# A change to a kernel

A Trainium2 kernel in raw Bass. Each change is traced through the code before it is run; then its result is given, and at the end why.

## The inputs

From the reference program:

~~~python
D_MODEL = 1024
BATCH = 1
SEQ = 512
DEPTH = 2
GRID_W = 64
Q_BLOCK = 128
N_BRANCHES = 4
BRANCH_WIDTH = 256
A_Q_HEADS = 4
A_KV_HEADS = 2
A_HEAD_DIM = 64
ROPE_THETA = 10000.0
SSM_HEADS = 4
SSM_HEAD_DIM = 64
SSM_GROUPS = 2
SSM_STATE = 128
SSM_CONV = 5
SSM_CHUNK = 128
DIFF_HEADS = 4
DIFF_QK_DIM = 32
DIFF_V_DIM = 64
REL_BUCKETS = 32
REL_MAX_DIST = 128
SGU_GROUPS = 4
SGU_GROUP_DIM = 64
SGU_CHUNK = 128
N_EXPERTS = 16
EC_CAPACITY = 2
D_FF_EXPERT = 1024
PLE_DIM = 256
EPS = 1e-6
IN_SIZES = (
    A_Q_HEADS * A_HEAD_DIM, A_KV_HEADS * A_HEAD_DIM, A_KV_HEADS * A_HEAD_DIM,
    SSM_HEADS * SSM_HEAD_DIM, SSM_HEADS * SSM_HEAD_DIM,
    SSM_GROUPS * SSM_STATE, SSM_GROUPS * SSM_STATE, SSM_HEADS, SSM_HEADS,
    DIFF_HEADS * 2 * DIFF_QK_DIM, DIFF_HEADS * 2 * DIFF_QK_DIM, DIFF_HEADS * DIFF_V_DIM,
    2 * SGU_GROUPS * SGU_GROUP_DIM,
)
IN_WIDTH = sum(IN_SIZES)
CONV_CH = SSM_HEADS * SSM_HEAD_DIM + 2 * SSM_GROUPS * SSM_STATE
HEAD_DIM = 64
BLOCK = 128
def setup_inputs(seed=0):
    out = dict(first_inputs(seed))
    for name, value in second_inputs(seed + 1).items():
        if name != "x":
            out[name + "_2"] = value
    return out
def setup_inputs(seed=0):
    import zlib
    import numpy as np
    out = dict(_drawn_inputs(seed))
    spreads = {}
    factors = {'g_qnorm': 8.0,
     'g_knorm': 8.0,
     'd_skip': 3.976,
     'g_sgu': 2.807,
     'b_spatial': 2.767,
     'g_ple': 4.825,
     'norm_g_2': 8.0,
     'b_ada_2': 6.608,
     'sinks_2': 64.0,
     'w_br_a_2': 2.898,
     'w_br_b_2': 2.775}
    for name, (base, spread) in spreads.items():
        noise = np.random.default_rng([zlib.crc32(name.encode()), seed]).standard_normal(out[name].shape)
        drawn = base * np.exp(spread * noise) if base else spread * noise
        out[name] = __import__('jax').numpy.asarray(drawn.astype(out[name].dtype))
    for name, factor in factors.items():
        out[name] = (out[name] * factor).astype(out[name].dtype)
    return out
~~~

## The kernel

This version passes the check below. Parts that the changes do not touch are left out, as marked.

~~~python
from contextlib import ExitStack
import math
import numpy as np
import concourse.bass as bass
from concourse import mybir
F32 = mybir.dt.float32
F32R = mybir.dt.float32r
ACT = mybir.ActivationFunctionType
ALU = mybir.AluOpType
AX_X = mybir.AxisListType.X
P = 128
S = 512
NT = S // P
D = 1024
KD = D // P
# ... lines 16 to 28 left out
SIGNALS = [
    "inputs_loaded", "stored", "vector_step", "scalar_step",
    "squares_ready", "var_ready", "root_ready", "rstd_ready", "scaled_by_vector", "scaled_by_scalar",
    "turned", "turned_taken_scalar",
# ... lines 33 to 36 left out
    "hi_ready", "lo_ready", "landed_0", "landed_1", "side_landed",
# ... lines 38 to 60 left out
def mixer_kernel(nc, a, out):
    with ExitStack() as ctx:
# ... lines 63 to 66 left out
        X = sb("residual", [P, NT, D])
# ... lines 68 to 80 left out
        Zr = sb("projected", [P, NT * IN1])
# ... lines 82 to 90 left out
        T = sb("work", [P, 6144])
# ... lines 92 to 96 left out
        PS = ctx.enter_context(nc.psum_tensor("ps", [P, 8, 512], F32))
        ident, ones = consts[:, 0:P], consts[:, P:2 * P]
# ... lines 99 to 106 left out
        p_T = T[:, 4096:5120].rearrange("p (k n) -> p k n", k=2)
        ple_side = T[:, 5120:6144].rearrange("p (k n) -> p k n", k=2)
        def ple_side_w(l, c):
            return a["w_ple"][l, :, c * 512:(c + 1) * 512].rearrange("(k p) n -> p k n", p=P)
        U = Zr[:, 0:NT * D].rearrange("p (t d) -> p t d", t=NT)
        bias_tiles = R[:, 4096:4096 + 4 * 896].rearrange("p (h c) -> p h c", h=4)
        skew = nc.dram_tensor("skew_scratch", (4, P * 1025), F32, kind="Internal").ap()
        bias_rows = nc.dram_tensor("bias_scratch", (4, 1024), F32, kind="Internal").ap()
        x_saved = nc.dram_tensor("residual_scratch", (S, D), F32, kind="Internal").ap()
        gate_saved = nc.dram_tensor("gate_scratch", (DEPTH, D), F32, kind="Internal").ap()
        modulation_saved = nc.dram_tensor("modulation_scratch", (DEPTH, P, 16), F32, kind="Internal").ap()
        def z_view(width):
            return Zr[:, 0:NT * width].rearrange("p (t d) -> p t d", t=NT)
        def load_constants():
            s = signals.stage()
            onehot, rel = T[0:32, 0:1024], small[0:32, 0:4]
            rows = T[0:4, 2048:3072].rearrange("p (b n) -> p b n", b=2)
            with nc.Block() as block:
                @block.sync
                def _(e):
                    e.dma_start(rel, a["rel_bias"]).then_inc(s["inputs_loaded"], 16)
                    e.dma_start(onehot, a["c_onehot"]).then_inc(s["inputs_loaded"], 16)
                    e.dma_start(X[:, :, :], a["x"][0, :, :].rearrange("(t p) d -> p t d", p=P)).then_inc(s["landed_0"], 16)
                    e.dma_start(consts[:, :], a["c_mats"]).then_inc(s["landed_0"], 16)
                    e.wait_ge(s["stage_b"], 2)
                    e.dma_start(bias_rows.rearrange("h (b n) -> h b n", b=2), rows).then_inc(s["stored"], 16)
                    e.wait_ge(s["stored"], 16)
                    e.wait_ge(s["landed_0"], 32)
                @block.tensor
                def _(e):
                    e.wait_ge(s["inputs_loaded"], 32)
                    for c in range(2):
                        e.matmul(PS[0:4, c, :], rel, onehot[:, c * 512:(c + 1) * 512], start=True, stop=True).then_inc(s["stage_c"], 1)
                @block.scalar
                def _(e):
                    for c in range(2):
                        e.wait_ge(s["stage_c"], c + 1)
                        e.activation(rows[:, c, :], PS[0:4, c, :], ACT.Copy).then_inc(s["stage_b"], 1)
        def turn_tensor(e, s, jobs, free):
            for j, srcs in enumerate(jobs):
                if j >= 4:
                    e.wait_ge(s[free], j - 3)
                for t, src in enumerate(srcs):
                    n = src.shape[-1]
                    ins = e.transpose(PS[0:n, j % 4, t * P:(t + 1) * P], src, ident)
                ins.then_inc(s["turned"], 1)
        turned = T[:, 1024:3072].rearrange("p (b n) -> p b n", b=4)
        def turn_to_float32(e, s, n, scale_col=None, bias_col=None):
            for j in range(n):
                e.wait_ge(s["turned"], j + 1)
                if j >= 4:
                    e.wait_ge(s["lo_ready"], j - 3)
                dst, src = turned[:, j % 4, :], PS[:, j % 4, :]
                if scale_col is None:
                    ins = e.activation(dst, src, ACT.Copy)
                elif bias_col is None:
                    ins = e.activation(dst, src, ACT.Copy, scale=scale_col[:, j:j + 1])
                else:
                    ins = e.activation(dst, src, ACT.Identity, scale=scale_col[:, j:j + 1], bias=bias_col[:, j:j + 1])
                ins.then_inc(s["turned_taken_scalar"], 1)
        def scaled_hi(e, s, n, scale_col):
            for j in range(n):
                e.wait_ge(s["turned"], j + 1)
                e.activation(T_hi[:, j, :], PS[:, j % 4, :], ACT.Copy, scale=scale_col[:, j:j + 1]).then_inc(s["turned_taken_scalar"], 1)
        def scaled_lo(e, s, n, scale_col):
            for j in range(n):
                e.wait_ge(s["turned_taken_scalar"], j + 1)
                e.scalar_tensor_tensor(T_lo[:, j, :], PS[:, j % 4, :], scale_col[:, j:j + 1], T_hi[:, j, :].bitcast(F32), ALU.mult, ALU.subtract).then_inc(s["lo_ready"], 1)
        def split_turned(e, s, n):
            for j in range(n):
                e.wait_ge(s["turned_taken_scalar"], j + 1)
                e.tensor_copy(T_hi[:, j, :], turned[:, j % 4, :]).then_inc(s["hi_ready"], 1)
                e.wait_ge(s["hi_ready"], j + 1)
                e.tensor_tensor(T_lo[:, j, :], turned[:, j % 4, :], T_hi[:, j, :].bitcast(F32), ALU.subtract).then_inc(s["lo_ready"], 1)
        def exact_products(e, dst, t, slot, kh, width, halves=2):
            w_hi = W_hi[:, slot, 0:4 * width].rearrange("p (k n) -> p k n", k=4)
            w_lo = W_lo[:, slot, 0:4 * width].rearrange("p (k n) -> p k n", k=4)
            for k in range(4):
                for m, (x, w) in enumerate(((T_hi, w_hi), (T_hi, w_lo), (T_lo, w_hi))):
                    ins = e.matmul(dst, x[:, 4 * kh + k, t * P:(t + 1) * P], w[:, k, :],
                                   start=kh == 0 and k == 0 and m == 0, stop=kh == halves - 1 and k == 3 and m == 2)
            return ins
        def norm_stage(loads, scale_col, bias_col=None, experts_of=None, save=False, slabs=None, ple=None):
# ... lines 190 to 195 stand in the diff
                    signals.zero_other(e)
                    if experts_of is not None or slabs is not None:
                        e.sem_clear(range(slot_loaded[0].num, slot_loaded[-1].num + 1))
                    for dst, src in loads:
                        e.dma_start(dst, src).then_inc(s["inputs_loaded"], 16)
                    if save:
                        e.dma_start(x_saved.rearrange("(t p) d -> p t d", p=P), X[:, :, :]).then_inc(s["stored"], 16)
                    if slabs is not None:
                        for q in range(3):
                            e.dma_start(ring_land[:, q, :], slabs(q)).then_inc(slot_loaded[q] if q else s["slab_landed_0"], 16)
                    if experts_of is not None:
                        for v in range(6):
                            load_expert_weights(e, experts_of, 0, v)
                    if loads:
                        e.wait_ge(s["inputs_loaded"], 16 * len(loads))
                    if save:
                        e.wait_ge(s["stored"], 16)
                @block.scalar
                def _(e):
                    st = Tally()
                    e.activation(root, ident[:, 0:4], ACT.Sqrt).then_inc(s["scalar_step"], st.add("scalar_step"))
                    for t in range(2):
                        e.wait_ge(s[st.name], st.value)
                        e.activation(junk, X[:, t, :], ACT.Square, accum_out=ssq[:, t:t + 1]).then_inc(s["scalar_step"], st.add("scalar_step"))
                    e.wait_ge(s[st.name], st.value)
# ... lines 221 to 229 stand in the diff
                        e.wait_ge(slot_loaded[0], EXPERT_LOADS + 16)
                        e.activation(W_hi[:, 0, :], landing[:, 0, :], ACT.Copy).then_inc(s["slab_hi"], 1)
                    if bias_col is None:
                        scaled_hi(e, s, KD, scale_col)
                    else:
                        turn_to_float32(e, s, KD, scale_col, bias_col)
                    if slabs is not None:
                        e.wait_ge(s["slab_landed_0"], 16)
                        e.activation(ring_hi[:, 0, :], ring_land[:, 0, :], ACT.Copy).then_inc(s["slab_hi"], 1)
                @block.vector
                def _(e):
                    st = Tally()
                    for t in range(2, NT):
                        if t > 2:
                            e.wait_ge(s[st.name], st.value)
                        e.tensor_tensor_reduce(squares, X[:, t, :], X[:, t, :], 1.0, 0.0, ALU.mult, ALU.add, ssq[:, t:t + 1]).then_inc(s["vector_step"], st.add("vector_step"))
                    e.wait_ge(s[st.name], st.value)
                    e.wait_ge(s["squares_ready"], 1)
                    e.tensor_scalar(var, ssq, 1.0 / D, EPS, ALU.mult, ALU.add).then_inc(s["var_ready"], 1)
# ... lines 249 to 256 stand in the diff
                        split_turned(e, s, KD)
                    if ple is not None:
                        e.wait_ge(s["slab_hi"], 1)
                        e.tensor_tensor(W_lo[:, 0, :], landing[:, 0, :], W_hi[:, 0, :].bitcast(F32), ALU.subtract).then_inc(s["slab_lo"], 1)
                    if slabs is not None:
                        e.wait_ge(s["slab_hi"], 1)
                        e.tensor_tensor(ring_lo[:, 0, :], ring_land[:, 0, :], ring_hi[:, 0, :].bitcast(F32), ALU.subtract).then_inc(s["slab_lo"], 1)
                @block.tensor
                def _(e):
                    if ple is not None:
                        e.wait_ge(slot_loaded[2], EXPERT_LOADS + 32)
# ... lines 268 to 276 stand in the diff
        def split_lo(e, s, kh, width):
            n = 4 * width
            e.tensor_tensor(W_lo[:, kh, 0:n], landing[:, kh, 0:n], W_hi[:, kh, 0:n].bitcast(F32), ALU.subtract).then_inc(s["lo_ready"], 1)
        def land(e, s, kh, src, width):
            e.dma_start(landing[:, kh, 0:4 * width].rearrange("p (k n) -> p k n", k=4), src.rearrange("(k p) n -> p k n", p=P)).then_inc(s[f"landed_{kh}"], 16)
        def rope_tile(e, s, st, step, x, heads, parts, table, t, tmp_a, tmp_b):
            n = 64 // parts // 2
            cos, sin = table[:, 0, t, :], table[:, 1, t, :]
            ta = tmp_a.rearrange("p (h d) -> p h d", h=heads)
            xv = x.rearrange("p h (a b n) -> p h a b n", a=parts, b=2)
            tv = tmp_b.rearrange("p (h a b n) -> p h a b n", h=heads, a=parts, b=2)
            sv = sin.rearrange("p (a b n) -> p a b n", a=parts, b=2)
            e.tensor_tensor(ta, x, cos.unsqueeze(1).to_broadcast([P, heads, 64]), ALU.mult).then_inc(s[step], st.add(step))
            for b in range(2):
                e.tensor_tensor(tv[:, :, :, b, :], xv[:, :, :, 1 - b, :], sv[:, :, b, :].unsqueeze(1).to_broadcast([P, heads, parts, n]), ALU.mult).then_inc(s[step], st.add(step))
            e.wait_ge(s[st.name], st.value)
            e.tensor_tensor(x, ta, tmp_b.rearrange("p (h d) -> p h d", h=heads), ALU.add).then_inc(s[step], st.add(step))
        x_pad = R[:, 0:6 * 516].rearrange("p (c n) -> p c n", c=6)
        xc = R[:, 4096:7168].rearrange("p (c n) -> p c n", c=6)
        dt_land = R[:, 7168:7232]
        dt_hi = nc.alloc_sbuf_tensor_at("dt_hi", [P, KD, 8], F32R, offset=branches_at + 4 * 7232)
        dt_lo = nc.alloc_sbuf_tensor_at("dt_lo", [P, KD, 8], F32R, offset=branches_at + 4 * 7296)
        FRONT_SLABS = 11
        def front_stage(l):
            s = signals.stage()
            Z = z_view(IN1)
            decay = X[:, :, :].rearrange("p t d -> p (t d)").rearrange("p (d t h n) -> p d t h n", d=2, t=NT, h=4)
            xw = R[:, 0:2048].rearrange("p (d t n) -> p d t n", d=2, t=NT)
            prev = R[:, 2048:4096].rearrange("p (d t n) -> p d t n", d=2, t=NT)
            th = T[:, 0:1024].rearrange("p (b n) -> p b n", b=2)
            Y = T[:, 0:1024].rearrange("p (t n) -> p t n", t=NT)
            spread = T[:, 1024:3072].rearrange("p (b h n) -> p b h n", b=4, h=4)
            zs = T[:, 1024:2048].rearrange("p (t n) -> p t n", t=NT)
            off = T[:, 2048:3072].rearrange("p (b n) -> p b n", b=4)
            ssm_row, dskip, gain = T[:, 3072:3332], T[:, 3072:3076], T[:, 3076:3332]
            junk, tmp = T[:, 3332:3588], T[:, 3588:3844]
            tok = T[:, 4096:6144].rearrange("p (t n) -> p t n", t=NT)
            dt_T = Z[0:8, 0, Z_XBC:Z_XBC + 512]
            dt_taken = s["relu_used"]
            cwb = small[:, 0:36]
            cw = cwb.rearrange("p (c k) -> p c k", c=6)
            dt_row, dtb, alog, ea = small[:, 40:56], small[:, 40:48], small[:, 48:56], small[:, 56:64]
            dtx = small[:, 64:96].rearrange("p (t c) -> p t c", t=NT)
            sp = small[:, 96:128].rearrange("p (t c) -> p t c", t=NT)
            dta = small[:, 160:192].rearrange("p (t c) -> p t c", t=NT)
            delta = small[:, 512:544].rearrange("p (t c) -> p t c", t=NT)
            acs = small[:, 544:576].rearrange("p (d t h) -> p d t h", d=2, t=NT)
            r_last = small[:, 576:608].rearrange("p (d t h) -> p d t h", d=2, t=NT)
            to_end = small[:, 608:640].rearrange("p (d t h) -> p d t h", d=2, t=NT)
            ssq, var, root, rstd = (small[:, 8 * i + 328:8 * i + 332] for i in range(4))
            Xf = X[:, :, :].rearrange("p t d -> p (t d)")
            places = [R[:, D * n:D * (n + 1)] for n in range(6)] + [Xf[:, D * n:D * (n + 1)] for n in range(4)]
            c_row, c_tanh = T[:, 4096:5120], T[:, 5120:6144]
            ada, b_ada, g_ada = small[:, 352:376], small[:, 376:400], small[:, 400:408]
            ada_landed = [s["landed_0"], s["landed_1"]]
            ada_groups = [(g, range(5 * g, min(5 * g + 5, 24))) for g in range(5)]
            landed = [s["slab_landed_0"], s["slab_landed_1"], s["slab_landed_2"]]
            pairs = [(d, t) for d in range(2) for t in range(NT)]
            state_bank = (6, 7, 4, 5)
            def by_channel(q):
                return q < 3 or q >= 9
            def first_step(q):
                return 2 * q if q < 3 else 6 + 4 * (q - 3) if q < 9 else 30 + 2 * (q - 9)
            def last_step(q):
                return first_step(q) + (1 if by_channel(q) else 3)
            def tile_of(q, n):
                return 2 * q + n if q < 3 else 6 + 4 * ((q - 3) // 2) + n if q < 9 else 18 + 2 * (q - 9) + n
            def step_of_tile(o):
                return o if o < 6 else 10 + 8 * ((o - 6) // 4) + (o - 6) % 4 if o < 18 else o + 12
            def h4(ap):
                return ap.rearrange("p (h n) -> p h n", h=4)
            def spread_h(ap):
                return ap.unsqueeze(2).to_broadcast([P, 4, 64])
            with nc.Block() as block:
                @block.sync
                def _(e):
                    signals.zero_other(e)
                    e.dma_start(cwb, a["conv_wb"][l, :, :]).then_inc(s["inputs_loaded"], 16)
                    e.dma_start(dt_row, a["dt_row"][l, :].partition_broadcast(P)).then_inc(s["inputs_loaded"], 16)
                    e.dma_start(ssm_row, a["ssm_row"][l, :].partition_broadcast(P)).then_inc(s["inputs_loaded"], 16)
# ... lines 357 to 391 left out
                def _(e):
# ... lines 393 to 414 left out
                    def steps_of_dt():
                        e.wait_ge(s["lo_ready"], 1)
# ... lines 417 to 420 left out
                    def turn_dt():
                        e.wait_ge(dt_taken, 1)
                        for t in range(NT):
                            ins = e.transpose(PS[:, 6, t * 8:(t + 1) * 8], dt_T[:, t * P:(t + 1) * P], ident[0:8, 0:8])
# ... lines 425 to 434 left out
                    def turn_tokens(t):
                        e.wait_ge(s["xc_ready"], 4)
                        e.wait_ge(s["stage_f"], 8)
                        for c in range(4):
                            ins = e.transpose(PS[:, 4 + t, c * P:(c + 1) * P], xc[:, c, t * P:(t + 1) * P], ident)
                        ins.then_inc(s["turned"], 1)
                    def gram(t):
                        if t < 2:
                            e.wait_ge(s["xc_ready"], 6)
                            e.wait_ge(s["turned_taken_scalar"], t + 1)
# ... lines 445 to 449 left out
                    def states(t):
                        e.wait_ge(s["scaled_by_vector"], t + 1)
                        e.wait_ge(s["turned_taken_scalar"], 4)
# ... lines 453 to 527 left out
                def _(e):
                    st = Tally()
                    def to_hi(q):
# ... lines 531 to 534 left out
                        e.activation(ring_hi[:, q % 3, :], ring_land[:, q % 3, :], ACT.Copy).then_inc(s["slab_hi"], 1)
                    def evict(o):
# ... lines 537 to 539 left out
                        if o < 6:
                            e.activation(x_pad[:, o, 2:514], src, ACT.Copy).then_inc(s["dense_scalar"], 1)
                        elif o < 10:
                            e.activation(Z[:, t, Z_Z:Z_Z + 256], src[:, 0:256], ACT.Copy, scale=0.5)
                            e.activation(Z[:, t, C_V:C_V + 256], src[:, 256:512], ACT.Copy).then_inc(s["dense_scalar"], 1)
                        elif o < 14:
                            e.activation(Z[:, t, A_QK:A_QK + 512], src, ACT.Copy).then_inc(s["dense_scalar"], 1)
                        elif o < 18:
                            e.activation(Z[:, t, D_UV:D_UV + 512], src, ACT.Copy).then_inc(s["dense_scalar"], 1)
                        else:
                            e.activation(Z[:, o - 18, C_Q:C_Q + 512], src, ACT.Copy).then_inc(s["dense_scalar"], 1)
# ... lines 551 to 560 left out
                    def take_tokens(t):
                        e.wait_ge(s["turned"], t + 1)
                        e.activation(tok[:, t, :], PS[:, 4 + t, :], ACT.Copy).then_inc(s["turned_taken_scalar"], 1)
# ... lines 564 to 568 left out
                    e.activation(dt_hi[:, :, :], dt_land.rearrange("p (k n) -> p k n", k=KD), ACT.Copy).then_inc(s["hi_ready"], 1)
# ... lines 570 to 574 left out
                    e.activation(dt_T, PS[0:8, 7, :], ACT.Copy).then_inc(dt_taken, 1)
# ... lines 576 to 579 left out
                    e.activation(sp, sp, ACT.Exp, scale=-1.0).then_inc(s["scalar_step"], st.add("scalar_step"))
# ... lines 581 to 630 left out
                    e.activation(c_tanh, c_row, ACT.Tanh, scale=0.5).then_inc(s["exp_done"], 1)
# ... lines 632 to 634 left out
                def _(e):
# ... lines 636 to 646 left out
                    for t in range(NT):
                        e.wait_ge(s["turned_taken_scalar"], t + 1)
                        e.tensor_tensor(h4(Y[:, t, :]), h4(tok[:, t, 0:256]), spread_h(dskip), ALU.mult).then_inc(s["pool_ready"], 1)
                @block.vector
                def _(e):
# ... lines 652 to 691 left out
                    def scale_to_end(t):
# ... lines 693 to 696 left out
                        ins.then_inc(s["scaled_by_vector"], 1)
# ... lines 698 to 735 left out
                    e.tensor_tensor(dt_lo[:, :, :], dt_land.rearrange("p (k n) -> p k n", k=KD), dt_hi[:, :, :].bitcast(F32), ALU.subtract).then_inc(s["lo_ready"], 1)
# ... lines 737 to 782 left out
                    for t in range(NT):
                        e.wait_ge(s["turned_taken_scalar"], t + 1)
# ... lines 785 to 802 left out
                    inner(e.reciprocal(rstd, root))
                    after_inner()
                    for t in range(NT):
                        inner(e.scalar_tensor_tensor(Z[:, t, Z_XBC:Z_XBC + 256], Y[:, t, :], rstd[:, t:t + 1], gain, ALU.mult, ALU.mult))
# ... lines 807 to 820 left out
        def embedding_stage(l):
            s = signals.stage()
            sg = T[:, 0:2048].rearrange("p (b n) -> p b n", b=4)
            tmp = T[:, 2048:4096].rearrange("p (b n) -> p b n", b=4)
            with nc.Block() as block:
                @block.sync
                def _(e):
                    signals.zero_other(e)
                    for kh in range(2):
                        if kh:
                            e.wait_ge(s["lo_ready"], 1)
# ... lines 832 to 835 left out
                def _(e):
                    for q in range(2):
                        for kh in range(2):
                            if q or kh:
                                e.wait_ge(s["lo_ready"], 2 * q + kh)
# ... lines 841 to 869 left out
                def _(e):
# ... lines 871 to 874 left out
                    def add(q):
                        for t in range(NT):
                            d = X[:, t, q * 512:(q + 1) * 512]
# ... lines 878 to 889 left out
        chosen = T[:, 3072:3584].rearrange("p (t n) -> p t n", t=NT)
# ... lines 891 to 893 left out
        router_w = T[:, 4096:4224].rearrange("p (k n) -> p k n", k=KD)
# ... lines 895 to 909 left out
        def route_stage(l):
            s = signals.stage()
            wr, aff = router_w, affinity
            aff_T, left, mask, ones_row, rank = (T[0:N_EXP, 512 * i + 512:512 * i + 1024] for i in range(5))
            top = T[0:N_EXP, 256:264]
            scores_T = T[0:N_EXP, 3072:3584]
# ... lines 916 to 918 left out
            with nc.Block() as block:
# ... lines 920 to 926 left out
                def _(e):
                    e.wait_ge(s["lo_ready"], 1)
# ... lines 929 to 933 left out
                    for t in range(NT):
                        ins = e.transpose(PS[:, 0, t * N_EXP:(t + 1) * N_EXP], scores_T[:, t * P:(t + 1) * P], ident[0:N_EXP, 0:N_EXP])
                    ins.then_inc(s["stage_a"], 1)
                    e.wait_ge(s["stage_c"], 1)
                    for t in range(NT):
                        ins = e.transpose(PS[0:N_EXP, 1, t * P:(t + 1) * P], aff[:, t, :], ident)
                    ins.then_inc(s["stage_d"], 1)
                    e.wait_ge(s["stage_f"], 1)
                    for t in range(NT):
                        ins = e.transpose(PS[:, 2, t * N_EXP:(t + 1) * N_EXP], rank[:, t * P:(t + 1) * P], ident[0:N_EXP, 0:N_EXP])
                    ins.then_inc(s["stage_g"], 1)
                @block.scalar
                def _(e):
                    e.wait_ge(s["product_ready"], 1)
                    e.activation(scores_T, PS[0:N_EXP, 3, :], ACT.Copy).then_inc(s["product_taken"], 1)
# ... lines 949 to 951 left out
                    e.activation(aff_T, PS[0:N_EXP, 1, :], ACT.Copy).then_inc(s["stage_e"], 1)
# ... lines 953 to 956 left out
                def _(e):
# ... lines 958 to 960 left out
                    e.tensor_tensor(router_lo[:, :, :], wr, router_hi[:, :, :].bitcast(F32), ALU.subtract).then_inc(s["lo_ready"], 1)
# ... lines 962 to 993 left out
        def expert_stage(l, gain_col):
            s = signals.stage()
            xe = Zr[:, 10240:11264].rearrange("p (k n) -> p k n", k=KD)
            sig, hid, hid_T = (T[:, 1024 * i:1024 * i + 1024] for i in range(3))
# ... lines 998 to 1000 left out
            with nc.Block() as block:
# ... lines 1002 to 1018 left out
                def _(e):
                    def gather(i):
                        for k in range(KD):
                            for t in range(NT):
                                ins = e.matmul(PS[:, 6 + k // 4, (k % 4) * P:(k % 4 + 1) * P], U[:, t, k * P:(k + 1) * P],
# ... lines 1024 to 1026 left out
                    def pair(i2, par, last):
                        i = i2 * 2 + par
                        for t in range(NT):
                            e.transpose(PS[:, 4, t * P:(t + 1) * P], chosen[:, t, :], ident)
# ... lines 1031 to 1049 left out
                        for k in range(KD):
                            ins = e.transpose(PS[:, 6 + k // 4, (k % 4) * P:(k % 4 + 1) * P], hid[:, k * P:(k + 1) * P], ident)
# ... lines 1052 to 1062 left out
                        e.wait_ge(s["lo_ready"], i + 1)
                        for q in range(8):
# ... lines 1065 to 1067 left out
                            for part in (result_hi, result_lo):
                                ins = e.matmul(PS[:, q % 4, :], spread[:, t * P:(t + 1) * P], part[:, half, :], start=part is result_hi, stop=part is result_lo)
# ... lines 1070 to 1078 left out
                def _(e):
                    with e.Fori(0, n_pairs) as i:
                        e.wait_ge(s["rotated"], i + 1)
                        e.activation(spread[:, :], PS[:, 4, :], ACT.Copy).then_inc(s["output_ready"], 1)
# ... lines 1083 to 1085 left out
                        e.activation(hid_T[:, 0:512], PS[:, 6, :], ACT.Copy).then_inc(s["stage_f"], 1)
                        e.wait_ge(s["weights_free"], i * 12 + 12)
                        e.wait_ge(s["pool_ready"], i + 1)
                        e.activation(result_hi[:, :, :], PS[:, 4:6, :], ACT.Copy, scale=slot_weight).then_inc(s["output_taken"], 1)
                @block.vector
                def _(e):
# ... lines 1092 to 1096 left out
                    def pair(i, last):
# ... lines 1098 to 1111 left out
                        e.scalar_tensor_tensor(result_lo[:, :, :], PS[:, 4:6, :], slot_weight, result_hi[:, :, :].bitcast(F32), ALU.mult, ALU.subtract).then_inc(s["lo_ready"], 1)
                        if not last:
                            take_gathered(i + 1)
                        for q in range(8):
                            t, half = q // 2, q % 2
                            d = X[:, t, half * 512:(half + 1) * 512]
# ... lines 1118 to 1126 left out
        def layer2_stage(l):
            s = signals.stage()
            Xf = X[:, :, :].rearrange("p t d -> p (t d)")
# ... lines 1130 to 1139 left out
            ln, wt = tiles(T[:, 0:2560], 2), tiles(T[:, 2560:5120], 2)
            relu = tiles(T[:, 5120:6144], 2)
            sg = tiles(T[:, 5120:6144], 2)
            Pr, Sl, PT = tiles(T[:, 0:2048], 4), tiles(T[:, 2048:4096], 4), tiles(T[:, 4096:5120], 2)
            row_out, tmp_out = T[:, 0:1024], T[:, 1024:1536].rearrange("p (b n) -> p b n", b=2)
# ... lines 1145 to 1154 left out
            def step(kind, taker, gives=None, **kw):
# ... lines 1156 to 1165 left out
                if gives is not None:
# ... lines 1167 to 1172 left out
            def copy_pair(name, first, dst, by, scale=1.0):
                q = weights(name)
                for h in range(2):
                    step("copy", by[h], (name, first + h), slab=q, half=h, dst=dst[:, first + h, :], rows=P, scale=scale)
# ... lines 1177 to 1195 left out
            step("copy", "V", ("ikw", 0), slab=q, half=0, dst=ikw[0:68, :], rows=68, scale=1.0)
            step("copy", "V", ("bk", 0), slab=q, half=1, dst=bk_T, rows=P, scale=1.0)
# ... lines 1198 to 1224 left out
            step("copy", "V", ("bv_T", 0), slab=q, half=0, dst=bv_T, rows=P, scale=1.0)
# ... lines 1226 to 1334 left out
            with nc.Block() as block:
                @block.sync
                def _(e):
                    signals.zero_other(e)
                    for q in range(slabs):
# ... lines 1340 to 1350 left out
                        if q == slabs - 4:
                            e.wait_ge(s["output_taken"], 8)
                            e.dma_start(X[:, :, :], x_saved.rearrange("(t p) d -> p t d", p=P)).then_inc(s["x_loaded"], 16)
                            e.dma_start(row_out, gate_saved[l, :].partition_broadcast(P)).then_inc(s["x_loaded"], 16)
                @block.tensor
                def _(e):
# ... lines 1357 to 1361 left out
                    def dense(i):
# ... lines 1363 to 1384 left out
                        elif kind == "turn_iw":
                            for t in range(NT):
                                ins = e.matmul(PS[:, b, 4 * t:4 * t + 4], ikw[64:68, t * P:(t + 1) * P], ident[64:68, 64:68], start=True, stop=True)
                        elif kind == "turn_bv":
                            for t in range(NT):
                                ins = e.transpose(PS[:, b, t * P:(t + 1) * P], bv_T[:, t * P:(t + 1) * P], ident)
# ... lines 1391 to 1416 left out
                    def logits(h):
# ... lines 1418 to 1422 left out
                        for kb in (0, 1, 3, 2):
# ... lines 1424 to 1427 left out
                            ins = e.matmul(z_ps[:, first:first + P], ident, neg_lt, start=False, stop=True)
# ... lines 1429 to 1447 left out
                    def attend(j):
                        def turn_probs(x):
                            for hh in range(2):
# ... lines 1451 to 1454 left out
                                for b in range(width(x) // P):
                                    ins = e.transpose(PS[:, 4 + hh, b * P:(b + 1) * P], Pr[:, u % 4, b * P:(b + 1) * P], ident)
# ... lines 1457 to 1501 left out
                def _(e):
                    st_ = Tally()
                    evicted, last = set(), -1
                    def to_hi(q):
# ... lines 1506 to 1509 left out
                        e.activation(ring_hi[:, q % 3, :], ring_land[:, q % 3, :], ACT.Copy).then_inc(s["slab_hi"], 1)
                    def merged_to_hi(c):
                        e.wait_ge(s["gate_done"], KD + c + 1)
                        e.activation(merged2_hi[:, c, :], merged2[:, c, :], ACT.Copy, scale=0.5).then_inc(s["merged_hi"], 1)
# ... lines 1514 to 1517 left out
                    def evict(i):
# ... lines 1519 to 1526 left out
                        if kind == "copy":
                            e.activation(st["dst"], PS[0:st["rows"], b, :], ACT.Copy, scale=st["scale"]).then_inc(s["dense_scalar"], 1)
                        elif kind == "tok":
                            e.activation(st["dst"], PS[:, b, 0:256], ACT.Copy).then_inc(s["dense_scalar"], 1)
                        elif kind == "turn_bv":
                            e.activation(bv, PS[:, b, :].rearrange("p (t n) -> p t n", t=NT), ACT.Copy).then_inc(s["dense_scalar"], 1)
                        elif kind == "silu":
                            if st["before"] is not None:
                                e.wait_ge(s["dense_vector"], st["before"])
                            e.activation(th[:, st["n"] % 2, :], PS[:, b, :], ACT.Tanh, scale=0.5).then_inc(s["dense_scalar"], 1)
# ... lines 1537 to 1541 left out
                        elif kind == "gate":
# ... lines 1543 to 1547 left out
                            e.activation(sg[:, g % 2, :], PS[:, b, :], ACT.Tanh, scale=0.5).then_inc(s["dense_scalar"], 1)
# ... lines 1549 to 1552 left out
                    def front(h):
# ... lines 1554 to 1559 left out
                        e.activation(z, z_ps, ACT.Copy).then_inc(s["stick_copied"], 1)
# ... lines 1561 to 1563 left out
                        e.activation(v, v, ACT.Exp, scale=-1.0).then_inc(s["scalar_step"], st_.add("scalar_step"))
# ... lines 1565 to 1569 left out
                    def attend(j):
                        def exps(x):
# ... lines 1572 to 1575 left out
                            for hh in range(2):
# ... lines 1577 to 1581 left out
                                if job["sinks"] is not None:
                                    h = job["sinks"][hh]
                                    e.activation(extra[:, u:u + 1], sink_row[:, h:h + 1], ACT.Exp, bias=nmax[:, u:u + 1]).then_inc(s["sink_done"], 1)
                        def take_probs(x):
                            n = width(x)
                            for hh in range(2):
# ... lines 1588 to 1591 left out
                                e.activation(PT[:, hh, 0:n], PS[:, 4 + hh, 0:n], ACT.Copy).then_inc(s["probs_turned_taken"], 1)
# ... lines 1593 to 1608 left out
                def _(e):
# ... lines 1610 to 1623 left out
                    def evict(i):
# ... lines 1625 to 1633 left out
                        if kind == "copy":
                            if st["scale"] == 1.0:
                                e.tensor_copy(st["dst"], PS[0:st["rows"], b, :]).then_inc(s["dense_vector"], 1)
                            else:
                                e.tensor_scalar(st["dst"], PS[0:st["rows"], b, :], st["scale"], None, ALU.mult).then_inc(s["dense_vector"], 1)
# ... lines 1639 to 1692 left out
                        elif kind == "out":
# ... lines 1694 to 1698 left out
                            inner(e.tensor_tensor(X[:, t, c], X[:, t, c], tmp_out[:, i % 2, :], ALU.add))
# ... lines 1700 to 1713 left out
                    def attend(j):
# ... lines 1715 to 1719 left out
                        def normalize(x):
# ... lines 1721 to 1725 left out
                            if jobs[x]["sinks"] is not None:
# ... lines 1727 to 1734 left out
                        def maxima(x):
# ... lines 1736 to 1747 left out
                            for hh in range(2):
                                col = slice(u + hh, u + hh + 1)
                                e.wait_ge(s["logits_taken"], u + hh + 1)
                                if job["sinks"] is None:
# ... lines 1752 to 1797 left out
        def late_stage(l):
# ... lines 1799 to 1801 left out
            sums = X[:, :, :].rearrange("p t d -> p (t d)").rearrange("p (c n) -> p c n", c=KD)
            def tiles(ap, n):
                return ap.rearrange("p (c n) -> p c n", c=n)
            QK, Pr, PT, sg = tiles(T[:, 0:2048], 4), tiles(T[:, 2048:4096], 4), tiles(T[:, 4096:5120], 2), tiles(T[:, 5120:6144], 2)
            side = rope_T[:, :, :].rearrange("p c (k n) -> p c k n", k=2)
            wide = [Z[:, t, 1024:1536] for t in range(NT)]
            qk_gain, sq, rope, turn_tmp = tiles(T[:, 2048:2432], 6), T[:, 2432:2816], T[:, 2816:3328].rearrange("p (c t n) -> p c t n", c=2, t=NT), T[:, 3328:3712]
            ws, wst = tiles(T[:, 4096:4608], 4), tiles(T[:, 4608:5120], 4)
# ... lines 1810 to 1822 left out
            def step(kind, by, gives=None, **kw):
# ... lines 1824 to 1826 left out
                if gives is not None:
# ... lines 1828 to 1910 left out
            with nc.Block() as block:
                @block.sync
                def _(e):
# ... lines 1914 to 1932 left out
                    for q in range(3, slabs):
                        if q == 19:
                            e.wait_ge(s["merged_ready"], KD)
                            e.dma_start(X[:, :, :], x_saved.rearrange("(t p) d -> p t d", p=P)).then_inc(s["x_loaded"], 16)
# ... lines 1937 to 1942 left out
                def _(e):
# ... lines 1944 to 1948 left out
                    def dense(i):
# ... lines 1950 to 1957 left out
                        if kind == "turn":
                            if st["after"] is not None:
                                e.wait_ge(s[st["after"][0]], st["after"][1])
                            for t, src in enumerate(st["srcs"]):
                                ins = e.transpose(PS[:, b, t * P:(t + 1) * P], src, ident)
# ... lines 1963 to 1990 left out
                    def attend(j):
                        def turn_probs(x):
                            if x < 8:
                                for hh in range(2):
# ... lines 1995 to 1998 left out
                                    for b in range(NT):
                                        ins = e.transpose(PS[:, 4 + hh, b * P:(b + 1) * P], Pr[:, u % 4, b * P:(b + 1) * P], ident)
# ... lines 2001 to 2004 left out
                            for b in range(NT):
                                ins = e.transpose(PS[:, 4 + x % 2, b * P:(b + 1) * P], Pr[:, 2 * x % 4, b * P:(b + 1) * P], ident)
# ... lines 2007 to 2049 left out
                def _(e):
                    st_ = Tally()
                    evicted, last = set(), -1
                    def to_hi(q):
# ... lines 2054 to 2057 left out
                        e.activation(ring_hi[:, q % 3, :], ring_land[:, q % 3, :], ACT.Copy).then_inc(s["slab_hi"], 1)
                    def merged_to_hi(c):
                        e.wait_ge(s["merged_sum"], c + 1)
                        e.activation(merged_hi[:, c, :], sums[:, c, :], ACT.Copy, scale=0.5).then_inc(s["merged_hi"], 1)
                    def evict(i):
# ... lines 2063 to 2069 left out
                        if st["kind"] == "turn":
                            e.activation(st["dst"], PS[:, i % 2, :], ACT.Copy).then_inc(s["dense_scalar"], 1)
                        else:
# ... lines 2073 to 2075 left out
                            e.activation(sg[:, g % 2, :], PS[:, i % 2, :], ACT.Tanh, scale=0.5).then_inc(s["dense_scalar"], 1)
# ... lines 2077 to 2084 left out
                    def attend(j):
# ... lines 2086 to 2095 left out
                        def take_probs(x):
                            if x < 8:
                                for hh in range(2):
# ... lines 2099 to 2101 left out
                                    e.activation(PT[:, hh, :], PS[:, 4 + hh, :], ACT.Copy).then_inc(s["probs_turned_taken"], 1)
# ... lines 2103 to 2105 left out
                            e.activation(PT[:, x % 2, :], PS[:, 4 + x % 2, :], ACT.Copy).then_inc(s["probs_turned_taken"], 1)
# ... lines 2107 to 2114 left out
                    for what, n in order:
# ... lines 2116 to 2122 left out
                        elif what == "gelu_b":
                            evict(last)
                            for t in range(NT):
                                e.wait_ge(s["stage_c"], t + 1)
                                e.activation(wide[t], wide[t], ACT.Sigmoid, scale=C).then_inc(s["stage_d"], 1)
# ... lines 2128 to 2142 left out
                def _(e):
# ... lines 2144 to 2155 left out
                    def evict(i):
# ... lines 2157 to 2191 left out
                        else:
                            d = X[:, st["t"], (st["i"] // 4) * 256:(st["i"] // 4 + 1) * 256]
# ... lines 2194 to 2340 left out
        def row_norm_stage(gain_name, store):
            s = signals.stage()
            gain = T[:, 0:D]
            junk = T[:, D:2 * D]
            ssq, var, root, rstd = (small[:, 4 * i:4 * i + 4] for i in range(4))
            with nc.Block() as block:
                @block.sync
                def _(e):
# ... lines 2349 to 2353 left out
                    if store:
                        for t in range(NT):
                            e.wait_ge(s["stage_a"], t + 1)
                            e.dma_start(out[0, t * P:(t + 1) * P, :], X[:, t, :]).then_inc(s["stored"], 16)
                        e.wait_ge(s["stored"], 16 * NT)
                @block.scalar
                def _(e):
                    st = Tally()
                    for t in range(NT):
                        if t:
                            e.wait_ge(s[st.name], st.value)
                        e.activation(junk, X[:, t, :], ACT.Square, accum_out=ssq[:, t:t + 1]).then_inc(s["scalar_step"], st.add("scalar_step"))
# ... lines 2366 to 2368 left out
                def _(e):
# ... lines 2370 to 2372 left out
                    e.reciprocal(rstd, root).then_inc(s["rstd_ready"], 1)
                    e.wait_ge(s["rstd_ready"], 1)
                    e.wait_ge(s["inputs_loaded"], 16)
                    for t in range(NT):
                        e.scalar_tensor_tensor(X[:, t, :], X[:, t, :], rstd[:, t:t + 1], gain, ALU.mult, ALU.mult).then_inc(s["stage_a"], 1)
# ... lines 2378 to 2390 left out
        with nc.Fori(0, DEPTH) as l:
# ... lines 2392 to 2394 left out
            norm_stage([(gain_col, columns("g_moe", l)), (router_w, a["w_router"][l, :, :].rearrange("(k p) n -> p k n", p=P))], gain_col, experts_of=l)
# ... lines 2396 to 2409 left out
def shape_constants():
# ... lines 2411 to 2417 left out
    mats = np.concatenate([np.eye(P), np.ones((P, P)), le, le.T, neg(lt), neg(le.T), neg(le), np.tile(np.arange(64), (P, 1)), (i % 64)[:, None], swap, twice, twice_swap, -le.T.astype(np.float32), -np.ones((P, P))], 1).astype(np.float32)
# ... lines 2419 to 2428 left out
    rope_T = np.stack([np.concatenate([c2, c2], 1).T, np.concatenate([s2, s2], 1).T], 1).astype(np.float32)
# ... lines 2430 to 2441 left out
def kernel(**inputs):
# ... lines 2443 to 2455 left out
    def by_rank(v, axis, start, groups, ranks):
# ... lines 2457 to 2460 left out
        turned = _np.swapaxes(cut, axis, axis + 1).reshape(lead + (n,) + tail)
        return _np.concatenate([v[index + (slice(0, start),)], turned, v[index + (slice(start + n, None),)]], axis)
# ... lines 2463 to 2505 left out
~~~

## The check

Each version is built for the chip and then run in the instruction-level simulator with its race detector on. The run must end, and the outputs must be finite and agree with the reference within bounds. A version can fail by a data race, a semaphore race, a deadlock, NaN or inf, wrong values, a read of memory that it has not written, or a refusal by the build. The simulator fills memory that was never written with NaN and refuses most reads of bytes that still belong to an earlier tile. The race detector takes semaphore waits and drains, with what follows from them, as order. Queue order serves between TensorE's matmuls and transposes, except in the row-tile case below; on another engine it does not order a compute instruction's write after an earlier compute instruction's read, whatever the distance. It also counts as data races, when nothing orders them, two engines on one PSUM bank and 32-partition quadrant, reads included; two matmuls from different row tiles of one tiling mode into one bank and quadrant; and two Pool instructions in which different Q7 cores both read or both write the same 16 partitions, the cores being counted from each operand's start partition. A wait on an engine's compute instruction covers its earlier compute instructions. Most reads of SBUF or PSUM bytes last written under another tensor's name are refused, padding included.

## Change 1, to the kernel above

~~~diff
--- before.py
+++ after.py
@@ -190,6 +190,7 @@
             s = signals.stage()
             junk, squares = T[:, 0:D], T[:, 3072:3072 + D]
             ssq, var, root, rstd = (small[:, 4 * i:4 * i + 4] for i in range(4))
+            diagonal = T[:, 0:NT * P].rearrange("p (t n) -> p t n", t=NT)
             with nc.Block() as block:
                 @block.sync
                 def _(e):
@@ -221,9 +222,6 @@
                     e.activation(junk[:, 0:1], ssq[:, 0:1], ACT.Copy).then_inc(s["squares_ready"], 1)
                     e.wait_ge(s["var_ready"], 1)
                     e.activation(root, var, ACT.Sqrt).then_inc(s["root_ready"], 1)
-                    e.wait_ge(s["rstd_ready"], 1)
-                    for t in range(2, NT):
-                        e.activation(U[:, t, :], X[:, t, :], ACT.Copy, scale=rstd[:, t:t + 1]).then_inc(s["scaled_by_scalar"], 1)
                     if loads:
                         e.wait_ge(s["inputs_loaded"], 16 * len(loads))
                     if ple is not None:
@@ -249,8 +247,8 @@
                     e.wait_ge(s["root_ready"], 1)
                     e.reciprocal(rstd, root).then_inc(s["rstd_ready"], 1)
                     e.wait_ge(s["rstd_ready"], 1)
-                    for t in range(2):
-                        e.tensor_scalar(U[:, t, :], X[:, t, :], rstd[:, t:t + 1], None, ALU.mult).then_inc(s["scaled_by_vector"], 1)
+                    for t in range(NT):
+                        e.tensor_scalar(diagonal[:, t, :], ident, rstd[:, t:t + 1], None, ALU.mult).then_inc(s["scaled_by_vector"], 1)
                     if bias_col is None:
                         scaled_lo(e, s, KD, scale_col)
                     else:
@@ -268,9 +266,15 @@
                         for t in range(NT):
                             for k in range(2):
                                 e.matmul(PS[:, 4 + t, :], p_T[:, k, t * P:(t + 1) * P], ple_side[:, k, :], start=k == 0, stop=k == 1)
-                    e.wait_ge(s["scaled_by_scalar"], 2)
-                    e.wait_ge(s["scaled_by_vector"], 2)
-                    turn_tensor(e, s, [[U[:, t, k * P:(k + 1) * P] for t in range(NT)] for k in range(KD)], free="lo_ready" if bias_col is None else "turned_taken_scalar")
+                    free = s["lo_ready" if bias_col is None else "turned_taken_scalar"]
+                    for k in range(KD):
+                        if k >= 4:
+                            e.wait_ge(free, k - 3)
+                        for t in range(NT):
+                            if k == 0:
+                                e.wait_ge(s["scaled_by_vector"], t + 1)
+                            ins = e.matmul(PS[:, k % 4, t * P:(t + 1) * P], X[:, t, k * P:(k + 1) * P], diagonal[:, t, :], start=True, stop=True)
+                        ins.then_inc(s["turned"], 1)
         def split_hi(e, s, kh, width):
             n = 4 * width
             e.activation(W_hi[:, kh, 0:n], landing[:, kh, 0:n], ACT.Copy).then_inc(s["hi_ready"], 1)
~~~

### Trace

1. The diff, hunk by hunk.
 - Hunk 1 adds `diagonal = T[:, 0:NT * P]`, viewed as [128, 4, 128], over columns 0 to 511 of T.
 - Hunk 2 removes from the scalar queue the wait on `rstd_ready` and the two writes of `U[:, 2..3, :]` that increment `scaled_by_scalar`.
 - Hunk 3 replaces the two vector writes of `U[:, 0..1, :]` by four writes of `diagonal[:, t, :]` (ident times rstd), each incrementing `scaled_by_vector`.
 - Hunk 4 replaces the tensor queue's two waits and `turn_tensor` call by matmuls of X blocks against `diagonal`, into PS banks 0 to 3, incrementing `turned`.

2. Arithmetic of the new product. The Trainium skill's TensorE page gives a matmul as `lhsT.T @ rhs`. With `lhsT = X[:, t, k*128:(k+1)*128]` and `rhs = diagonal[:, t, :]`, entry (c, n) is the sum over p of X[p, t, 128k+c] times ident[p, n] rstd[p, t], which is X[n, t, 128k+c] rstd[n, t]. That equals the transpose of the old U block. K, M and N are 128 each, so all four t fill columns 0 to 511 of bank k % 4. The values in `turned` are unchanged apart from rounding.

3. Flags. Each matmul has `start=True, stop=True`. For k = 0, t = 1 clears the written bits of bank 0, where t = 0 has already put its columns. The PSUM page says only bits are cleared, not data, and nothing accumulates onto columns 0 to 127 afterwards. No sum is lost.

4. Does `diagonal` meet `junk`? `junk = T[:, 0:D]` covers columns 0 to 1023, written on the scalar queue by the two Square activations and by `junk[:, 0:1]`. The first Square waits on `scalar_step` for the Sqrt, the second for the first, and the last copy waits for both; it increments `squares_ready` by 1. The vector queue waits on `squares_ready`, then on `root_ready`, which follows, and only then writes `diagonal`. All junk writes are ordered before the diagonal writes, so this pair closes.

5. Does `diagonal` meet other parts of T? `turned` is columns 1024 to 3071, `squares` 3072 to 4095, `p_T` 4096 to 5119, `ple_side` 5120 to 6143 and `router_w` 4096 to 4223. None touches 0 to 511. A DMA in `loads` could land there only through call sites, one of which is printed: it loads `gain_col` and `router_w`. The other call sites are left out.

6. Counts on `scaled_by_vector`. Vector increments at t = 0, 1, 2, 3 give 1, 2, 3, 4. The tensor queue at k = 0 waits for 1, 2, 3, 4 before the matching matmul. At k = 1, 4 and 7 no wait is needed, because the value 4 was met. Each write of `diagonal` is preceded by `e.wait_ge(s["rstd_ready"], 1)`, so rstd is read after its reciprocal completes. No cycle arises: the vector queue reaches these writes before it waits on anything from `turned`.

7. Bank reuse. At k = 4 the wait is `free >= 1`, at k = 7 `free >= 4`. With `bias_col is None`, free is `lo_ready`, and `scaled_lo` reads PS bank j % 4 after the scalar activation of that bank has incremented `turned_taken_scalar`. So both readers of bank 0 are finished when k = 4 overwrites it. With a bias, `turn_to_float32` is the only reader of the bank and increments `turned_taken_scalar`. These are the same thresholds as `turn_tensor` (`j - 3`). The ple matmuls occupy banks 4 to 7. No bank conflict is found.

8. Removed waits. The scalar queue no longer waits for `rstd_ready`, but its remaining work reads `scale_col`, `bias_col` and PS after waits on `inputs_loaded` and `turned`. It no longer reads rstd. `scaled_by_scalar` has lost both its increments and its wait in this stage. No wait hangs. X is only read here, by the tensor queue and by the save DMA, so two readers do not conflict.

9. Operand legality. `ident` as vector input, `rstd[:, t:t+1]` as a pointer scalar and an SBUF output are all on partitions 0 to 127. The matmul takes X and diagonal from SBUF, and the passing kernel already multiplies `rel` by `onehot`, a slice of T, in the same manner. PSUM output is 128 fp32 columns within a bank. The operands close.

10. Who else read U? It is `Zr[:, 0:NT * D]`, the first 4096 columns of `projected`. Both removed blocks wrote it; together they wrote all four t. Searching the printed lines for readers: the old `turn_tensor` call is gone, but in `expert_stage` `gather` still has `ins = e.matmul(PS[:, 6 + k // 4, (k % 4) * P:(k % 4 + 1) * P], U[:, t, k * P:(k + 1) * P],` for k in 0..7 and t in 0..3. That reads all 4096 columns.

11. Is U refilled between the norm and the gather? The call `norm_stage([... g_moe ..., router_w], gain_col, experts_of=l)` precedes the routing and expert work in the loop. `route_stage`'s printed lines write scores, affinities and ranks in T, not U. Expert_stage itself takes `gain_col`, which fits a gather of tokens that are normalized but not yet gained. No printed line writes U after the change. Portions of route_stage and expert_stage are left out, but the removed blocks were the printed source of those values.

12. What bytes does gather now find? Zr is one tensor, also viewed by `z_view(IN1)` in the front stage, with writes such as `Z[:, t, Z_Z:Z_Z + 256]`, `Z[:, t, A_QK:A_QK + 512]` and `Z[:, o - 18, C_Q:C_Q + 512]`; `late_stage` writes `wide` there. So the first pass finds projections and branch results, not X times rstd. They are largely finite. Whether some column of the first 4096 is never written cannot be settled, since the Z offsets and several writers are left out; a gap would give an unwritten read instead.

13. Effect. Take i = 0, k = 0: bank 6 columns 0 to 127 receive a selection over stale Z values. They feed the expert hidden layer, then `result_hi`, then additions into X, and so to the output. Routing uses the correct T_hi and T_lo, so tokens are chosen properly but their expert inputs are unrelated numbers. Both trips of the depth loop suffer.

14. Weighing. Ordering, banks, counts and legality of the new diagonal path hold on the printed lines. The certain fault is the lost producer of U for the expert gather, met on every schedule. The forecast is finite outputs outside the bounds, with a smaller possibility that an unwritten column of Zr is read first.

Verdict before the run: it gives wrong values (chance of passing: 4 in 100).

### Result

The version read memory that it had not written, or went out of bounds.

~~~text
RuntimeError: Attempt to read data for sbuf tensor projected (id: 14) accessed memory that's potentially conflicting with
  - merged_lo_53 (line 83, 
~~~

## Trying a fix

Steps 10 and 11 found the lost writer of `U`. The message's `projected` is `Zr`, whose first 4096 columns are `U`; `merged_lo_53`, placed at line 83, is likely the last writer of bytes that `gather` reads. The message is cut there and names no reading instruction.

~~~diff
--- before.py
+++ after.py
@@ -223,4 +223,8 @@
                     e.wait_ge(s["var_ready"], 1)
                     e.activation(root, var, ACT.Sqrt).then_inc(s["root_ready"], 1)
+                    if experts_of is not None:
+                        e.wait_ge(s["rstd_ready"], 1)
+                        for t in range(NT):
+                            e.activation(U[:, t, :], X[:, t, :], ACT.Copy, scale=rstd[:, t:t + 1]).then_inc(s["scaled_by_scalar"], 1)
                     if loads:
                         e.wait_ge(s["inputs_loaded"], 16 * len(loads))
~~~

The four scalar writes cover all 4096 columns under the name `projected` before the expert stage, while the turning still uses `diagonal`. They wait for `rstd_ready`, which needs only `root_ready`, so no cycle arises. `X` is only read, and nothing counts `scaled_by_scalar` here. The remaining risks are a left-out reader of `U` after another norm stage, or a fault in the diagonal path that the first message hid. Both look small. Chance of passing: 86 in 100.

The patched version passed the check.

The pass confirms that `U` rewritten before the expert stage suffices, with the diagonal product kept for every norm stage; the patched version was not run on a chip. It does not prove `gather` was the refused reader, since no instruction was shown. The patch cures the fault. It gives up part of hunk 2: with `experts_of`, the scalar queue again waits for `rstd_ready` and writes all four tiles. The first two could instead return to the vector queue.

## Why change 1 failed

The deciding rule comes from the message and the check: most reads of SBUF or PSUM bytes last written under another tensor's name are refused. Before the change, the four `U` writes in the norm stage put these bytes under their own name again before `gather`.

A chip would be harmed by the code alone: it has no name check, and `gather` would take leftover bytes in place of the scaled residual, giving wrong expert inputs (not run).

The trace in hindsight. The cause was found in steps 10 and 11; the class was missed in step 12. It says "Zr is one tensor, also viewed by `z_view(IN1)`" and concludes "the first pass finds projections and branch results". That assumes the last writer used the name `projected`, and considers only an unwritten column as the alternative. The printed code shows a tensor placed by address, which can lie over another: `dt_hi = nc.alloc_sbuf_tensor_at("dt_hi", ..., offset=branches_at + 4 * 7232)`. With the check's rule on names, an overlay on `Zr` should have been ranked ahead of wrong values. The printed lines do not place `merged_lo`, so the pair itself could not be named. Steps 13 and 14 carry the same assumption on, in "stale Z values" and in the forecast of finite outputs.

Steps 2 to 4 hold, and the patched version passed with the diagonal product in use. Step 7 holds: with a bias, `split_turned` reads `turned`, not PS, so `turn_to_float32` is the only reader of the bank. Step 8's "No wait hangs" holds, since increments and wait of `scaled_by_scalar` went together. Its list of the readers of `X` is incomplete: the Square activations and `tensor_tensor_reduce` read `X` in this stage too. They are reads as well, so no conflict follows.

To carry over. When a change removes the writes of a buffer whose local reader is replaced, search every later stage for that buffer's name, and where tensors are overlaid by address ask under which name its bytes were last written before forecasting wrong values.
